# A change to a kernel

A Trainium2 kernel in raw Bass. Each change is traced through the code before it is run; then its result is given, and at the end why.

## The inputs

From the reference program:

~~~python
D_MODEL = 2048
BATCH = 1
SEQ = 512
DEPTH = 1
ATTN_HEADS = 8
ATTN_QK_DIM = 64
ATTN_V_DIM = 2 * ATTN_QK_DIM
ATTN_QK_WIDTH = ATTN_HEADS * 2 * ATTN_QK_DIM
ATTN_WIDTH = ATTN_HEADS * ATTN_V_DIM
Q_BLOCK = 128
MLSTM_HEADS = 4
MLSTM_QK_DIM = 128
MLSTM_V_DIM = 256
MLSTM_QK_WIDTH = MLSTM_HEADS * MLSTM_QK_DIM
MLSTM_WIDTH = MLSTM_HEADS * MLSTM_V_DIM
CONV_WIDTH = 4
CHUNK = 64
N_MEM = 256
CROSS_HEADS = 4
CROSS_HEAD_DIM = 128
CROSS_WIDTH = CROSS_HEADS * CROSS_HEAD_DIM
D_FF = 4 * D_MODEL
EPS = 1e-6
IN_WIDTHS = (ATTN_QK_WIDTH, ATTN_QK_WIDTH, ATTN_WIDTH, 2 * MLSTM_QK_WIDTH, MLSTM_WIDTH, MLSTM_WIDTH, MLSTM_HEADS, MLSTM_HEADS, D_MODEL, D_MODEL)
IN_WIDTH = sum(IN_WIDTHS)
kernel_name = "hybrid_diffattn_mlstm_gated_block"
_drawn_inputs = setup_inputs
def setup_inputs(seed: int = 0) -> dict:
    key = jax.random.key(seed)
    ks = iter(jax.random.split(key, 40))
    f32 = jnp.float32
    def normal(shape, scale):
        return jax.random.normal(next(ks), shape, f32) * scale
    def gain(shape):
        return 1.0 + normal(shape, 0.02)
    L = DEPTH
    return {
        "x": normal((BATCH, SEQ, D_MODEL), 1.0),
        "mem": normal((BATCH, N_MEM, D_MODEL), 1.0),
        "norm_mix": gain((L, D_MODEL)),
        "w_in": normal((L, D_MODEL, IN_WIDTH), D_MODEL ** -0.5),
        "b_igate": normal((L, MLSTM_HEADS), 0.1),
        "b_fgate": jnp.broadcast_to(jnp.linspace(3.0, 6.0, MLSTM_HEADS, dtype=f32), (L, MLSTM_HEADS)) + normal((L, MLSTM_HEADS), 0.1),
        "conv_w": normal((L, CONV_WIDTH, 2 * MLSTM_QK_WIDTH), CONV_WIDTH ** -0.5),
        "conv_b": normal((L, 2 * MLSTM_QK_WIDTH), 0.02),
        "lam_q1": normal((L, ATTN_QK_DIM), 0.1),
        "lam_k1": normal((L, ATTN_QK_DIM), 0.1),
        "lam_q2": normal((L, ATTN_QK_DIM), 0.1),
        "lam_k2": normal((L, ATTN_QK_DIM), 0.1),
        "attn_norm": gain((L, ATTN_V_DIM)),
        "mlstm_norm": gain((L, MLSTM_WIDTH)),
        "w_attn_br": normal((L, ATTN_WIDTH, D_MODEL), ATTN_WIDTH ** -0.5),
        "w_mlstm_br": normal((L, MLSTM_WIDTH, D_MODEL), MLSTM_WIDTH ** -0.5),
        "w_out": normal((L, D_MODEL, D_MODEL), D_MODEL ** -0.5),
        "norm_cross": gain((L, D_MODEL)),
        "norm_mem": gain((L, D_MODEL)),
        "w_cq": normal((L, D_MODEL, CROSS_WIDTH), D_MODEL ** -0.5),
        "w_ckv": normal((L, D_MODEL, 2 * CROSS_WIDTH), D_MODEL ** -0.5),
        "w_co": normal((L, CROSS_WIDTH, D_MODEL), CROSS_WIDTH ** -0.5),
        "norm_mlp": gain((L, D_MODEL)),
        "w_up": normal((L, D_MODEL, D_FF), D_MODEL ** -0.5),
        "w_down": normal((L, D_FF, D_MODEL), D_FF ** -0.5),
        "norm_final": gain((D_MODEL,)),
    }
def setup_inputs(seed=0):
    import zlib
    import numpy as np
    out = dict(_drawn_inputs(seed))
    spreads = {}
    factors = {'norm_mix': 3.127,
     'b_igate': 64.0,
     'conv_b': 8.0,
     'lam_k1': 8.0,
     'lam_q2': 8.0,
     'attn_norm': 7.312,
     'mlstm_norm': 8.0,
     'norm_cross': 8.0,
     'norm_mem': 8.0,
     'norm_mlp': 9.848,
     'norm_final': 7.45}
    for name, (base, spread) in spreads.items():
        noise = np.random.default_rng([zlib.crc32(name.encode()), seed]).standard_normal(out[name].shape)
        drawn = base * np.exp(spread * noise) if base else spread * noise
        out[name] = __import__('jax').numpy.asarray(drawn.astype(out[name].dtype))
    for name, factor in factors.items():
        out[name] = (out[name] * factor).astype(out[name].dtype)
    return out
~~~

## The kernel

This version passes the check below. Parts that the changes do not touch are left out, as marked.

~~~python
import math
from contextlib import ExitStack
import numpy as np
import concourse.bass as bass
from concourse import mybir
F32 = mybir.dt.float32
F32R = mybir.dt.float32r
ACT = mybir.ActivationFunctionType
ALU = mybir.AluOpType
AX = mybir.AxisListType.X
P = 128
SEQ = 512
D = 2048
NT = SEQ // P
KD = D // P
# ... lines 16 to 26 left out
BLK = 512
# ... lines 28 to 35 left out
B_ABR, B_MBR, B_OUT, B_CQ, B_CO, B_FF = 18, 22, 26, 30, 31, 35
# ... lines 37 to 39 left out
UP_FRESH = ("P1", "P2", "P7")
UNITS = 14
RING = 4
N_UP = 16
N_BLOCKS = 32
OPERANDS = ("P1", "P4", "P2", "P5", "P6", "P7", "P3")
OPERANDS_Q7 = ("P1", "P4", "P2", "P5", "C12", "P6", "P7", "P3")
OPERAND_POS = {"P1": 4, "P4": 4, "P2": 5, "P5": 8, "C12": 9, "P6": 10, "P7": 11, "P3": 12}
SUM_POS = {"S1": 6, "S2": 7, "S3": 10, "S4": 11}
# ... lines 49 to 54 stand in the diff
SUM_STORES = (2, 4, 2)
SUM_LOADS = ((5, 5), (3, 0))
class Wide_no:
    def __init__(self, i, loads):
        self.turn, self.first, self.rows, self.opens, self.loaded = 0, i, i % 2, i % 2 == 0, 16 * (loads + i % 2 + 1)
    def units(self, i):
        return UNITS * self.first + i
# ... lines 62 to 67 left out
class Block_no:
    def __init__(self, turn, per, first):
        self.turn, self.per, self.first = turn, per, first
    def of(self, n, i=0):
        return self.turn * (self.per * n) + (self.first * n + i)
# ... lines 73 to 75 left out
    def units(self, i):
        return self.of(UNITS, UNITS * N_WIDE + i)
# ... lines 78 to 81 left out
    def loads(self):
        return self.of(16, 512 + 16)
    def next(self, by=1):
        return Block_no(self.turn, self.per, self.first + by)
def operand_list(b):
    return OPERANDS_Q7 if isinstance(b.turn, int) and b.of(1) >= N_UP - 2 else OPERANDS
def operands_before(b, name):
    extra = 1 if isinstance(b.turn, int) and b.of(1) == N_UP - 1 else 0
# ... lines 90 to 95 stand in the diff
def stage_before(b, name):
    i = operand_list(b).index(name)
    per = (3, 2, 2)[i % STAGES]
    extra = 1 if isinstance(b.turn, int) and b.of(1) == N_UP - 1 and i % STAGES == 1 else 0
    return b.of(per, extra + i // STAGES)
def uses_before(blk, m):
    return blk - (1 if m >= 2 and blk >= 2 else 0)
# ... lines 103 to 106 left out
        self.eng, self.sem, self.n, self.turn = eng, sem, 0, 0
# ... lines 108 to 111 left out
def hybrid_layer(nc, x, mem, norm_mix, w_in, b_igate, b_fgate, conv_w, conv_b, lam_q1, lam_k1, lam_q2, lam_k2,
# ... lines 113 to 115 left out
    KB = 1024
    NG = NT * MH
    def at(name, offset, shape, dt=F32):
        return nc.alloc_sbuf_tensor_at(name, shape, dt, offset=int(offset))
# ... lines 120 to 159 left out
    RAW = cursor[0]
# ... lines 161 to 164 left out
    A = RAW + 64 * KB
# ... lines 166 to 193 left out
    S = R2 + 32 * KB + 256
# ... lines 195 to 218 left out
    cqT = at("cqT", S + 2 * KB, [P, CH, SEQ])
    probT = [at("probT0", S + 10 * KB, [P, SEQ]), at("probT1", R + 24 * KB, [P, SEQ])]
    fhi = [at(f"fhi{s}", RAW + (32 + 4 * s) * KB, [P, 2 * BLK], F32R) for s in range(RING)]
    flo = [at(f"flo{s}", RAW + (48 + 4 * s) * KB, [P, 2 * BLK], F32R) for s in range(RING)]
    flat = [at(f"flat{s}", RAW + s * 8 * KB, [P, 4 * BLK]) for s in range(4)]
    assert mix_end - mix_start >= 4 * KB
    mix = [at("mix0", mix_start, [P, 2 * BLK]), at("mix1", S + 18 * KB, [P, 2 * BLK])]
# ... lines 226 to 237 stand in the diff
    c11 = (c11_0, c11_1)
    operand_tile = {"P4": c22, "P2": c21, "C12": c12, "P5": s1, "P6": s2, "P7": c12, "P3": c21}
    x_half = [at("x_half0", S + 2 * KB, [P, 2, D]), at("x_half1", R + 16 * KB, [P, 2, D])]
    SIDE_AT = ({"P1": A, "P2": A + 8 * KB, "P6": A + 32 * KB, "P7": A + 40 * KB, "P5": R, "P4": R + 8 * KB, "P3": A + 16 * KB},
               {"P1": A + 24 * KB, "P2": A + 48 * KB, "P6": A + 56 * KB, "P7": R2, "P5": R2 + 8 * KB, "P4": R2 + 16 * KB,
                "P3": R2 + 24 * KB})
    sides = [{n: at(f"side_{n}_{i}", SIDE_AT[i][n], [P, 2, 4, 256], F32R) for n in PRODUCTS} for i in range(2)]
    side_c12 = at("side_c12", A + 32 * KB, [P, 2, 4, 256], F32R)
    gain_f = at("gain_f", A, [P, D])
    junk_l = [at(f"junk_l{m}", A + (8 + 4 * m) * KB, [P, D // 2]) for m in range(NT)]
    junk_r = [at(f"junk_r{i}", (A + (40 + 2 * i) * KB) if i < 4 else R + 2 * (i - 4) * KB, [P, BLK]) for i in range(2 * NT)]
    sum_place = [at(f"sum_place{i}", (R, R + 8 * KB, R2 + 16 * KB, R + 16 * KB)[i], [P, 2, 4, 256], F32R) for i in range(4)]
    sum_f = [at(f"sum_f{i}", (R, R + 8 * KB, R2 + 16 * KB)[i] + 4 * KB, [P, 4, 256]) for i in range(3)]
    wide_mix = [[at(f"wide_mix{i}_{u}", (R2, R)[i] + (24 + 4 * u) * KB, [P, 2 * BLK]) for u in range(2)] for i in range(2)]
    CK = S + 14 * KB
# ... lines 253 to 260 stand in the diff
    hid_dram = nc.dram_tensor("hid_scratch", [8, 8, P, 2, 2, BLK], F32).ap()
    sem = nc.alloc_semaphore
    vec_loaded, if_loaded, fin_loaded = (
        sem(n) for n in ("vec_loaded", "if_loaded", "fin_loaded"))
    mo_loaded = sem("mo_loaded")
    x_again = [sem(f"x_again{j}") for j in range(4)]
# ... lines 267 to 275 left out
    bank_free = [sem(f"bank_free{m}") for m in range(4)]
# ... lines 277 to 302 left out
    x2_sq, x2T_full, x2T_hi, x3_sq, f_stat, f_rs_ok = (
        sem(n) for n in ("x2_sq", "x2T_full", "x2T_hi", "x3_sq", "f_stat", "f_rs_ok"))
    x_part = sem("x_part")
# ... lines 306 to 309 left out
    unit_hi, unit_lo, unit_used, act_read, dve_read, hid_ready, sum_ready, side_hi, side_lo, mix_w_ready, pair_free = (
        sem(n) for n in ("unit_hi", "unit_lo", "unit_used", "act_read", "dve_read", "hid_ready", "sum_ready", "side_hi",
                         "side_lo", "mix_w_ready", "pair_free"))
    def wait_bank(eng, blk, m, n_last, turn=0, per=4, last_bank=3):
# ... lines 314 to 317 left out
    def freed(blk, m, turn=0):
        return turn + (uses_before(blk, m) + 1)
    def score_bank(h, half):
        return (acc if h % 2 else aux)[half]
    def x_parts(name):
        return X_PARTS.index(name) + 1
    def bank_pair(s, name):
        i = PRODUCTS.index(name) % 2
# ... lines 326 to 333 stand in the diff
        return part.rearrange("p (k n) -> p k n", k=2 if down else 4)
    def piece_of(slot, half, down):
        n = BLK if down else 256
        return tiles(flat[slot][:], down)[:, :, n * half:n * (half + 1)]
    def operand_source(b, name):
        return c11[b.first % 2] if name == "P1" else operand_tile[name]
    UP_SLOT = {"P1": (0, 0), "P2": (1, 0), "P7": (0, 0), "P5": (0, 1), "P4": (1, 1)}
    DOWN_SLOT = {"P1": (0, 0), "P2": (1, 0), "P7": (0, 1), "P5": (0, 0), "P4": (1, 0), "P3": (1, 1)}
# ... lines 342 to 378 left out
    def cols(k, n=P):
        return slice(k * n, (k + 1) * n)
# ... lines 381 to 383 left out
    def _(sp):
        def load(n, slot, src, turn=0, per=0):
# ... lines 386 to 410 left out
        def load_wide(slot, b, first_column, ready, count):
            k = 8 * (slot // 2) + 4 * b.rows + 2 * (slot % 2)
            sp.wait_ge(ready, count)
            sp.dma_start(tiles(flat[slot][:], True), w_in_v[:, k:k + 2, first_column:first_column + 2 * BLK]).then_inc(raw_loaded[slot], 16)
        def load_sum(rows, name, p, used):
            sp.wait_ge(unit_used, used)
# ... lines 417 to 433 left out
        for g, lo in enumerate((9, 10, 13, 14)):
            sp.wait_ge(unit_lo, values_1.units(lo))
# ... lines 436 to 440 left out
        sp.dma_start(place_at(0), sums_at(0, "P6")).then_inc(place_loaded(0), 16)
        sp.dma_start(place_at(1), sums_at(0, "P7")).then_inc(place_loaded(1), 16)
# ... lines 443 to 445 left out
        sp.dma_start(place_at(3), sums_at(0, "P5")).then_inc(place_loaded(3), 16)
# ... lines 447 to 455 left out
        for g, lo in enumerate((9, 10, 13, 14)):
            sp.wait_ge(unit_lo, state_values_1.units(lo))
# ... lines 458 to 461 left out
        def gate_tile(k):
            if 2 <= k < KD + 2:
                sp.wait_ge(bank_free[(k - 2) % 4], freed(B_ABR + (k - 2) // 4, (k - 2) % 4))
            elif k >= KD + 2:
                sp.wait_ge(ys_ready, k - 1 - KD)
            sp.dma_start(gate_in[k % 2][:], gates_dram[k // 4, :, cols(k % 4, SEQ)]).then_inc(gate_loaded[k % 2], 16)
        def residual(j):
            sp.dma_start(xs[:, :, cols(j, BLK)], x_v[:, :, cols(j, BLK)]).then_inc(x_again[j], 16)
# ... lines 470 to 476 left out
        for j in range(1, 8):
# ... lines 478 to 480 left out
            if j == 6:
                sp.wait_ge(hm_lo, KD // 2)
# ... lines 483 to 507 left out
        def load_side(i, q, name, used=None):
            src = hid_dram[q, PRODUCTS.index(name)].rearrange("q p h a n -> p (q h a n)")
            if used is not None:
                sp.wait_ge(unit_used, used)
            sp.dma_start(sides[i][name][:].bitcast(F32).rearrange("p h k n -> p (h k n)"), src).then_inc(side_loaded[i][PRODUCTS.index(name) // 4], 16)
# ... lines 513 to 533 left out
        first = Block_no(0, 2, 0)
        for slot in range(4):
            load_up(slot, first, lo_ready, G_FF - 3 + slot)
            for j in {2: (0,), 3: (1, 2, 3)}.get(slot, ()):
                for m in range(4):
                    sp.wait_ge(bank_free[m], freed(B_CO + j, m))
                sp.dma_start(x2_dram[:, :, cols(j, BLK)], xs[:, :, cols(j, BLK)]).then_inc(x2_stored, 16)
# ... lines 541 to 639 left out
    def _(act):
        step = Steps(act, act_step)
        def split(n, turn=0, per=0):
# ... lines 643 to 665 left out
        def evac(blk, m, n_last, dst, src, turn=0, last_bank=3):
# ... lines 667 to 681 left out
        for first, count, src in ((V_MIX, 16, norm_mix), (V_MEM, 16, norm_mem), (V_CROSS, 16, norm_cross),
                                  (V_MLP, 16, norm_mlp), (V_CB, 8, conv_b), (V_ATT, 1, attn_norm), (V_ML, 8, mlstm_norm)):
# ... lines 684 to 711 left out
        def score_operands_hi(h, first=False):
# ... lines 713 to 761 left out
                    wide_copy(first, {5: "P1", 9: "P6", 11: "P7"}[n], tile)
# ... lines 763 to 765 left out
                    wide_copy(first, "P3", tile)
                unit_split_hi(second, n, True)
        wide_hi(values_0, values_1, 2, value_tile)
        act.wait_ge(unit_used, values_1.units(12))
        split(G_K)
        act.wait_ge(unit_used, values_1.units(UNITS))
        for j in range(2):
            for g in range(4):
                split(G_K + 4 * j + g + 1)
                if j and g == 0:
                    act.wait_ge(bank_free[0], freed(B_K, 0))
# ... lines 777 to 780 left out
        nc.scalar.activation(wif_parts[:, :, 0:2 * MH], wif_raw[:], ACT.Copy).then_inc(wif_hi_ok, 1)
        def gate_evac(blk, m, n_last, turn):
            wait_bank(act, blk, m, n_last, turn)
            nc.scalar.activation(gate_out[:, m, :], acc[m][:], ACT.Tanh, scale=0.5).then_inc(bank_free[m], 1)
        def gate_store(blk, turn, first):
            act.wait_ge(bank_free[3], freed(blk, 3, turn))
            act.dma_start(gates_dram[ds(turn + first, 1)].rearrange("a p n -> p (a n)"),
                          gate_out[:].rearrange("p k t -> p (k t)")).then_inc(gate_stored, 16)
        def attention_head(h, first=False, last=False):
            for g in range(NT):
                n, done = (g + 1) * P, h * NT + (g + 1)
                act.wait_ge(max_ready, done)
# ... lines 793 to 809 left out
                act.wait_ge(mixT_full, done)
                nc.scalar.activation(wmixT[:, 0:n], aux[2][:, 0:n], ACT.Copy).then_inc(mixT_ready, 1)
                if g == 3:
                    gate_evac(B_GATE, 1, G_GATE + 3, h)
                act.wait_ge(att_full, done)
# ... lines 815 to 819 left out
        attention_head(0, first=True)
# ... lines 821 to 827 left out
        nc.scalar.activation(ifT[:], aux[0][0:4 * MH, :], ACT.Copy).then_inc(ifT_ready, 1)
        wide_hi(state_values_0, state_values_1, RING, state_value_tile)
        act.wait_ge(unit_used, state_values_1.units(12))
        split(G_MQK)
        act.wait_ge(unit_used, state_values_1.units(UNITS))
        def silu_exponential(k):
            act.wait_ge(bank_free[k % 4], freed(B_MQK + k // 4, k % 4))
# ... lines 835 to 838 left out
        for j in range(2):
            for g in range(4):
# ... lines 841 to 845 left out
                if j == 0:
                    for k in (2 * g, 2 * g + 1):
                        nc.scalar.activation(br_hi[:, k, :], aqT[:, k, :], ACT.Copy).then_inc(att_hi, 1)
# ... lines 849 to 871 left out
        for m in range(4):
            nc.scalar.activation(moT[:, 4 + m, :], acc[m][:], ACT.Tanh, scale=0.5).then_inc(bank_free[m], 1)
# ... lines 874 to 884 left out
        def output_hi(k):
            act.wait_ge(hm_ready, 2 * (NG - MH + k // 2 + 1))
            nc.scalar.activation(br_hi[:, k, :], hmT[:, k, :], ACT.Copy).then_inc(hm_hi, 1)
# ... lines 888 to 902 left out
        for j in range(4):
            for g in range(2):
                split(G_MBR + 2 * j + g + 1)
            for k in range(4 * j, 4 * j + 4):
                act.wait_ge(ys_ready, k + 1)
                nc.scalar.activation(act_hi[:, k, :], ysum[k % 2][:], ACT.Copy).then_inc(y_hi, 1)
        def squares(blk, m, j, done, before, turn=0):
            act.wait_ge(bank_free[m], freed(blk, m, turn))
            if before is not None:
                act.wait_ge(done, before)
            nc.scalar.activation(junk[:], xs[:, m, cols(j, BLK)], ACT.Square, accum_out=x_sums[:, m, j:j + 1]).then_inc(done, 1)
# ... lines 914 to 942 left out
        for h in range(CH):
            act.wait_ge(cT_full, 2 * h + 1)
            nc.scalar.activation(probT[0][:], aux[2][:], ACT.Copy).then_inc(cT_act, 1)
# ... lines 946 to 950 left out
            nc.scalar.activation(coT_hi[:, h, :], acc[2 + h % 2][:], ACT.Copy).then_inc(co_hi, 1)
        def mlp_input(k):
            kk, bank = k % 8, aux[k % 4][:].rearrange("p (t n) -> p t n", t=2)
            act.wait_ge(x2T_full, k + 1)
            gain = vec[:, V_MLP + k:V_MLP + k + 1]
            if k < 8:
                nc.scalar.activation(b11_hi[:, kk, :], bank[:, 0], ACT.Identity, scale=gain)
                nc.scalar.activation(x_top[:, kk], bank, ACT.Identity, scale=gain).then_inc(x2T_hi, 1)
            else:
                nc.scalar.activation(x_low[:, :, 0, kk, :], bank, ACT.Identity, scale=gain)
                nc.scalar.activation(x_low_f[:, :, 1, kk, :], bank, ACT.Identity, scale=gain).then_inc(x2T_hi, 1)
        block0 = Block_no(0, 2, 0)
        for j in range(4):
# ... lines 964 to 974 left out
            squares(B_CO + j, 3, j, x2_sq, 4 * j + 3)
        act.wait_ge(granule_used, G_FF)
        unit_split_hi(block0, 2, False)
        unit_split_hi(block0, 3, False)
        for k in range(12, KD):
            mlp_input(k)
        act.wait_ge(x_part, x_parts("T2 b"))
        nc.scalar.activation(t2_hi[:], x_top[:, :, 0], ACT.Copy).then_inc(x2T_hi, 1)
# ... lines 983 to 1006 stand in the diff
            if name in ("P1", "P4", "P2", "C12"):
                act.wait_ge(hid_ready, b.of(8, 2 * ("P1", "P4", "P2", "C12").index(name) + 2))
            else:
                act.wait_ge(sum_ready, b.of(4, 8 + ("P5", "P6", "P7", "P3").index(name) + 1))
            st = stage(b, name)
            if not b.opens or operand_list(b).index(name) >= STAGES:
                act.wait_ge(stage_stored[st], 16 * SUM_STORES[st] + stage_before(b, name) * 16)
            nc.scalar.activation(staged[st][:, 0], operand_source(b, name)[:], ACT.Copy).then_inc(side_hi, 1)
        def store_operand(b, name):
            i = 7 if name == "C12" else PRODUCTS.index(name)
            dst = hid_dram[ds(b.turn * (b.per // 2) + b.first // 2, 1), i, :, :, b.first % 2, :].rearrange("q p h n -> p (q h) n")
            act.wait_ge(side_lo, operands_before(b, name) + 1)
            act.dma_start(dst, staged[stage(b, name)][:].bitcast(F32)).then_inc(stage_stored[stage(b, name)], 16)
        def operands_at(b, n):
            for name in operand_list(b):
                if OPERAND_POS[name] == n - 1:
                    store_operand(b, name)
            if n == 0:
# ... lines 1025 to 1030 stand in the diff
                    operand_hi(b, name)
        def up_block(b):
            first = isinstance(b.turn, int) and b.of(1) == 0
            for n in range(UNITS):
                if n in (5, 9, 11):
                    product_read(b, {5: "P1", 9: "P6", 11: "P7"}[n])
                if not first or n >= RING:
                    unit_split_hi(b, n, False)
                if first and n == 5:
                    nc.scalar.activation(t1_hi[:], t1_f[:], ACT.Copy).then_inc(x2T_hi, 1)
                if first and n == 6:
                    act.wait_ge(x_part, x_parts("P6 lo"))
                    nc.scalar.activation(x_top_r[:, :, 0], x_top[:, :, 1], ACT.Copy).then_inc(x2T_hi, 1)
# ... lines 1044 to 1067 left out
        for n in range(8):
            act.wait_ge(raw_loaded[2 * (n // 4) + n % 2], last.loads())
            act.wait_ge(unit_used, last.units(n - RING + 1))
            nc.scalar.activation(tiles(fhi[ring(last, n)][:], True), plain_source(n), ACT.Copy).then_inc(unit_hi, 1)
# ... lines 1072 to 1075 left out
        def left_scale(m):
# ... lines 1077 to 1079 left out
            nc.scalar.activation(left, left, ACT.Copy, scale=f_rs[:, m:m + 1]).then_inc(out_left, 1)
# ... lines 1081 to 1089 left out
    def _(dve):
        step = Steps(dve, dve_step)
        def split(n, turn=0, per=0):
# ... lines 1093 to 1116 left out
        def transposed_lo(k, hi_ok, bank, dst, hi, gain, done):
            dve.wait_ge(hi_ok, k + 1)
            nc.vector.scalar_tensor_tensor(out=dst, in0=bank, scalar=vec[:, gain + k:gain + k + 1], in1=hi.bitcast(F32),
                                           op0=ALU.mult, op1=ALU.subtract).then_inc(done, 1)
# ... lines 1121 to 1149 left out
        for m in range(4):
            wait_bank(dve, B_CKV, m, G_CKV + 3)
            nc.vector.tensor_tensor(ckT[:, m, :], acc[m][:, 0:MEM], rs_row[:], ALU.mult).then_inc(bank_free[m], 1)
# ... lines 1153 to 1162 left out
        nc.vector.tensor_scalar(lam_s[0:1, 1:2], lam_s[0:1, 0:1], -LAM_INIT, None, ALU.add).then_inc(lam_val, 1)
# ... lines 1164 to 1173 left out
        def x_sum(rows, name):
            f, f1, f2 = sum_f[SUM_PLACE[name]], sum_f[SUM_PLACE["P5"]], sum_f[SUM_PLACE["P6"]]
            done = 4 * (1 - rows) + SUM_ORDER.index(name)
            def hi(row, half):
                return x_quarter(act_hi, rows, row, half).bitcast(F32)
            def lo(row, half):
# ... lines 1180 to 1187 left out
            if done:
                dve.wait_ge(sum_ready, done)
# ... lines 1190 to 1193 left out
        def x_sum_lo(rows, name):
            p = SUM_PLACE[name]
            dve.wait_ge(side_hi, 4 * (1 - rows) + SUM_ORDER.index(name) + 1)
            nc.vector.tensor_tensor(sum_place[p][:, 1], sum_f[p][:], sum_place[p][:, 0].bitcast(F32), ALU.subtract).then_inc(side_lo, 1)
        def wide_land(b, name, tile):
            half, side_ = LAND[name]
            i = PRODUCTS.index(name)
            dve.wait_ge(unit_used, b.units(2 * i + 2))
# ... lines 1202 to 1206 left out
        dve.wait_ge(xT_hi_ok, KD)
        dve.wait_ge(xT_lo_ok, KD)
# ... lines 1209 to 1235 left out
                            wide_land(b, {7: "P2", 13: "P5"}[n], tile)
                    else:
                        if n == 1:
                            wide_land(first, "P4", tile)
# ... lines 1240 to 1245 left out
            wide_land(second, "P4", tile)
            split(next_granule)
            wide_land(second, "P3", tile)
# ... lines 1249 to 1270 left out
        def attention_head(h, last=False):
            step.turn = h * steps_per_head
            step(nc.vector.tensor_scalar(alibi[:], alibi[:], 0.5, None, ALU.mult))
            for g in range(NT):
                n, done = (g + 1) * P, h * NT + (g + 1)
# ... lines 1276 to 1391 left out
        def unit_first(u):
# ... lines 1393 to 1395 left out
            nc.vector.tensor_tensor(ew[:], aux[0][:, 0:P], above[:], ALU.add).then_inc(masked_ready, 1)
# ... lines 1397 to 1402 left out
        def unit_second(u):
# ... lines 1404 to 1418 left out
            elif u < NG - MH:
                nc.vector.scalar_tensor_tensor(out=state[:, h, :], in0=state[:, h, :], scalar=weight[:, 3, u:u + 1],
                                               in1=aux[3][:, 0:MV + 1], op0=ALU.mult, op1=ALU.add).then_inc(c_ready, 1)
# ... lines 1422 to 1433 left out
        def attention_part(j, m):
# ... lines 1435 to 1437 left out
            nc.vector.scalar_tensor_tensor(out=y1T[:, k, :], in0=gate_in[k % 2][:], scalar=1.0, in1=acc[m][:],
                                           op0=ALU.add, op1=ALU.mult).then_inc(bank_free[m], 1)
# ... lines 1440 to 1442 left out
        def output_gate(half):
# ... lines 1444 to 1446 left out
            else:
                dve.wait_ge(bank_free[3], freed(B_MO + 1, 3))
# ... lines 1449 to 1482 left out
        for j in range(4):
            for g in range(2):
                split(G_MBR + 2 * j + g + 1)
            for m in range(4):
                k = 4 * j + m
                dve.wait_ge(gate_loaded[k % 2], ((KD + k) // 2 + 1) * 16)
                wait_bank(dve, B_MBR + j, m, G_MBR + 2 * j + 1)
                nc.vector.scalar_tensor_tensor(out=ysum[k % 2][:], in0=gate_in[k % 2][:], scalar=1.0, in1=acc[m][:],
                                               op0=ALU.add, op1=ALU.mult).then_inc(bank_free[m], 1)
                dve.wait_ge(bank_free[m], freed(B_MBR + j, m))
                nc.vector.tensor_tensor(ysum[k % 2][:], ysum[k % 2][:], y1T[:, k, :], ALU.add).then_inc(ys_ready, 1)
# ... lines 1494 to 1498 left out
        for j in range(4):
# ... lines 1500 to 1504 left out
            for m in range(4):
# ... lines 1506 to 1510 left out
                nc.vector.scalar_tensor_tensor(out=xs[:, m, cols(j, BLK)], in0=acc[m][:], scalar=0.5,
                                               in1=xs[:, m, cols(j, BLK)], op0=ALU.mult, op1=ALU.add).then_inc(bank_free[m], 1)
# ... lines 1513 to 1539 left out
        def cross_output_lo(h):
            dve.wait_ge(co_hi, h + 1)
            nc.vector.tensor_tensor(coT_lo[:, h, :], acc[2 + h % 2][:], coT_hi[:, h, :].bitcast(F32), ALU.subtract).then_inc(co_lo, 1)
# ... lines 1543 to 1562 left out
        def top_inputs(g):
            k = slice(4 * g, 4 * g + 4)
            dve.wait_ge(x2T_hi, 4 * g + 4)
            nc.vector.tensor_tensor(b11_lo[:, k], x_top[:, k, 0], b11_hi[:, k].bitcast(F32), ALU.subtract).then_inc(x_part, 1)
            input_sum(g, "T1").then_inc(x_part, 1)
        def low_sums(g):
            dve.wait_ge(x2T_hi, 8 + 4 * g + 4)
# ... lines 1570 to 1579 left out
        def sum_lo(i, out, source, hi):
            dve.wait_ge(x2T_hi, KD + i)
            nc.vector.tensor_tensor(out, source, hi.bitcast(F32), ALU.subtract).then_inc(x_part, 1)
        block0 = Block_no(0, 2, 0)
        for j in range(4):
# ... lines 1585 to 1589 left out
            for m in range(4):
                wait_bank(dve, B_CO + j, m, G_CO + j)
                nc.vector.tensor_tensor(xs[:, m, cols(j, BLK)], acc[m][:], xs[:, m, cols(j, BLK)], ALU.add).then_inc(bank_free[m], 1)
# ... lines 1593 to 1600 left out
        def mlp_scale():
            dve.wait_ge(x2_sq, 16)
            step(nc.vector.reduce_sum(m_sum[:], x_sums[:], AX))
            step(nc.vector.tensor_scalar(m_var[:], m_sum[:], 1.0 / D, EPS, ALU.mult, ALU.add))
            step(nc.vector.reciprocal(m_inv[:], m_var[:]))
        low_sums(1)
        low_lo(0, 1)
        weight_sum(block0, "a1", False)
        weight_sum(block0, "b1", False)
        sum_lo(1, t2_lo[:], x_top[:, :, 0], t2_hi[:])
# ... lines 1611 to 1623 stand in the diff
                dve.wait_ge(hid_ready, b.of(8, 8))
            else:
                dve.wait_ge(sum_ready, b.of(4, 8 + k))
            first = c11[b.first % 2]
            out, p, q, op = ((s1, c12, c22, ALU.add), (s2, s1, first, ALU.subtract), (c12, first, c12, ALU.subtract),
                             (c21, c21, s2, ALU.subtract))[k]
            nc.vector.tensor_tensor(out[:], p[:], q[:], op).then_inc(sum_ready, 1)
        def operand_lo(b, name):
            st = stage(b, name)
            dve.wait_ge(side_hi, operands_before(b, name) + 1)
            nc.vector.tensor_tensor(staged[st][:, 1], operand_source(b, name)[:], staged[st][:, 0].bitcast(F32),
                                    ALU.subtract).then_inc(side_lo, 1)
# ... lines 1636 to 1641 stand in the diff
                    feature_sum(b, name)
            for name in operand_list(b):
                if OPERAND_POS[name] == n:
                    operand_lo(b, name)
        def up_block(b):
            first = isinstance(b.turn, int) and b.of(1) == 0
            for n in range(UNITS):
# ... lines 1649 to 1668 left out
        def land(b, name):
            half, side_ = LAND[name]
            d, i = b.first - N_UP, PRODUCTS.index(name)
            dve.wait_ge(unit_used, b.units(2 * i + 2))
# ... lines 1673 to 1731 left out
        for m in range(NT):
            dve.wait_ge(z_full, m + 1)
            for j in range(2):
                nc.vector.scalar_tensor_tensor(out=tile_cols(m, 2 + j), in0=z_bank(m, j)[:], scalar=m_inv[:, m:m + 1],
                                               in1=tile_cols(m, 2 + j), op0=ALU.mult, op1=ALU.add).then_inc(z_landed, 1)
# ... lines 1737 to 1746 left out
    def _(pe):
        def product(blk, n, granules, operands, turn=0, blk_per=1, n_per=0, banks=4, width=BLK, hooks=None, inputs=None,
                    tile_input=None):
            hooks = hooks or {}
            for g in range(granules):
# ... lines 1752 to 1758 left out
                for m in range(banks):
                    if g == 0 and blk + m > 0 and uses_before(blk, m) > 0:
                        pe.wait_ge(bank_free[m], turn * blk_per + uses_before(blk, m))
# ... lines 1762 to 1798 left out
        def memory_scales():
            pe.wait_ge(rs_diag_ok, MT)
            pe.wait_ge(pool_const, 2)
            pe.wait_ge(memT_hi_ok, KD - 3)
            pe.wait_ge(memT_lo_ok, KD - 3)
# ... lines 1804 to 1824 left out
        pe.wait_ge(xT_hi_ok, KD)
        pe.wait_ge(xT_lo_ok, KD)
# ... lines 1827 to 1831 left out
        def wide_unit(b, n, bank_ready, sum_loads):
# ... lines 1833 to 1836 left out
            if u == 0:
# ... lines 1838 to 1844 left out
                elif name == "P6":
                    pe.wait_ge(side_lo, 8)
# ... lines 1847 to 1852 left out
            w_hi, w_lo = (f[ring(b, n)][:].rearrange("p (k n) -> p k n", k=2) for f in (fhi, flo))
            for m, bank in enumerate(pair):
                for i in range(2):
                    k = 2 * u + i
                    nc.tensor.matmul(bank[:], a_hi[:, k, cols(m)], w_hi[:, i, :], start=k == 0 and name in FRESH, stop=False,
                                     skip_group_check=True)
                    nc.tensor.matmul(bank[:], a_hi[:, k, cols(m)], w_lo[:, i, :], start=False, stop=False,
                                     skip_group_check=True)
                    ins = nc.tensor.matmul(bank[:], a_lo[:, k, cols(m)], w_hi[:, i, :], start=False, stop=k == 3,
                                           skip_group_check=True)
            ins.then_inc(unit_used, 1)
        def queries_out(p):
            for m in (2 * p, 2 * p + 1):
                pe.wait_ge(bank_free[m], freed(B_Q + 1, m))
# ... lines 1867 to 1939 left out
        def gates_out(p):
            for m in (2 * p, 2 * p + 1):
                pe.wait_ge(bank_free[m], freed(B_GATE + HEADS - 1, m))
# ... lines 1943 to 1999 left out
        def waits(hi, lo, turn=0, per=0):
            def inputs(g):
                pe.wait_ge(hi, turn * per + GR * (g + 1))
                pe.wait_ge(lo, turn * per + GR * (g + 1))
# ... lines 2004 to 2009 left out
        def residual_transposes(k, blk, full, hi, lo):
            def piece():
                for m in range(4):
                    pe.wait_ge(bank_free[m], freed(blk + k // 4, m))
                if k >= 4:
                    pe.wait_ge(hi, k - 3)
                    if lo:
                        pe.wait_ge(lo, k - 3)
# ... lines 2018 to 2023 left out
        def cross_scores(h):
            pe.wait_ge(bank_free[h], freed(B_CQ, h))
            if h == 0:
                pe.wait_ge(x1T_lo, KD)
            if h == 1:
                pe.wait_ge(bank_free[0], freed(B_CQ, 0))
# ... lines 2030 to 2040 left out
        for h in range(CH):
# ... lines 2042 to 2053 left out
            nc.tensor.matmul(acc[2 + h % 2][:], cv[:, 1, cols(h)], probT[1][:], start=False, stop=True).then_inc(co_full, 1)
# ... lines 2055 to 2062 left out
        for j in range(4):
            hooks = x2_tiles(j - 1) if j else {}
            product(B_CO + j, G_CO + j, 1, tokens(coT_hi, coT_lo), hooks=hooks, tile_input=None if j else head_output)
        def up_unit(b, n, hooks=None):
            first = isinstance(b.turn, int) and b.of(1) == 0
            name, u = PRODUCTS[n // 2], n % 2
            pe.wait_ge(unit_lo, b.units(n + 1))
# ... lines 2070 to 2097 stand in the diff
                    ins.then_inc(unit_used, 1)
                for piece in (hooks or {}).get(m, ()):
                    piece()
        def down_unit(b, n):
            name, u, d = PRODUCTS[n // 2], n % 2, b.first - N_UP
            i_ = (d // 2) % 2
            pe.wait_ge(unit_lo, b.units(n + 1))
            if u == 0:
                if d % 2 == 0 and name in ("P1", "P5"):
                    h, loads = (0, 4) if name == "P1" else (1, 3)
# ... lines 2108 to 2115 stand in the diff
            w_hi, w_lo = (f[ring(b, n)][:].rearrange("p (k n) -> p k n", k=2) for f in (fhi, flo))
            for m, bank in enumerate(bank_pair(d % 2, name)):
                for i in range(2):
                    k = 2 * u + i
                    nc.tensor.matmul(bank[:], a_hi[:, k, cols(m)], w_hi[:, i, :], start=k == 0 and name in FRESH, stop=False,
                                     skip_group_check=True)
                    nc.tensor.matmul(bank[:], a_hi[:, k, cols(m)], w_lo[:, i, :], start=False, stop=False,
                                     skip_group_check=True)
                    ins = nc.tensor.matmul(bank[:], a_lo[:, k, cols(m)], w_hi[:, i, :], start=False, stop=k == 3,
                                           skip_group_check=True)
            ins.then_inc(unit_used, 1)
# ... lines 2127 to 2129 left out
        def plain_step(m, j, n, k0):
            w_hi, w_lo = (f[ring(last, n)][:].rearrange("p (k n) -> p k n", k=2) for f in (fhi, flo))
            for i in range(2):
                a_hi, a_lo = plain_side(m, k0 + i)
                bank = z_bank(m, j)[:]
# ... lines 2135 to 2159 left out
        for n in range(4):
# ... lines 2161 to 2166 left out
            ins.then_inc(unit_used, 1)
# ... lines 2168 to 2190 left out
~~~

## The check

Each version is built for the chip and then run in the instruction-level simulator with its race detector on. The run must end, and the outputs must be finite and agree with the reference within bounds. A version can fail by a data race, a semaphore race, a deadlock, NaN or inf, wrong values, a read of memory that it has not written, or a refusal by the build. The simulator fills memory that was never written with NaN and refuses most reads of bytes that still belong to an earlier tile.

## Change 1, to the kernel above

~~~diff
--- before.py
+++ after.py
@@ -49,6 +49,8 @@
 UP_MIX_POS = {0: "a0", 1: "b0", 2: "a1", 3: "b1", 5: "c0", 6: "c1", 8: "d0", 9: "d1"}
 DOWN_MIX_POS = {0: "a0", 1: "b0", 2: "a1", 3: "b1", 4: "c0", 5: "c1", 7: "d0", 8: "d1"}
 STAGES = 3
+MERGED = ("P2", "P3", "P4", "P5")
+READS = ("C11 h", "C11", "C22 h", "C22", "C21 h", "C21", "C12")
 N_WIDE = 4
 SUM_PLACE = {"P5": 2, "P6": 0, "P3": 1, "P7": 1}
 SUM_ORDER = ("P5", "P6", "P3", "P7")
@@ -90,6 +92,8 @@
     return b.of(7, 8 + extra + operand_list(b).index(name))
 def operands_until(b, by):
     return 8 + b.of(7, 1 - 7 * by + 7 if isinstance(b.turn, int) and b.of(1) == N_UP - 1 and by == 1 else 7 - 7 * by)
+def reads(b, name, by=0):
+    return b.of(len(READS), READS.index(name) + 1 - len(READS) * by)
 def stage(b, name):
     return operand_list(b).index(name) % STAGES
 STAGE_TOTAL = tuple((N_UP - 2) * n + 2 * len(OPERANDS_Q7[i::STAGES]) for i, n in enumerate((3, 2, 2)))
@@ -226,12 +230,14 @@
     b11_hi, b11_lo = (at(f"b11_{n}", A + 8 * i * KB, [P, 8, 256], F32R) for i, n in enumerate(("hi", "lo")))
     x_low, x_low_f = (at(n, A + 32 * KB, [P, 2, 2, 8, 256], dt) for n, dt in (("x_low", F32R), ("x_low_f", F32)))
     x_top, x_top_r = (at(n, R + 16 * KB, [P, 8, 2, 256], dt) for n, dt in (("x_top", F32), ("x_top_r", F32R)))
-    t1_hi, t1_lo = (at(f"t1_{n}", S + (2 + 8 * i) * KB, [P, 8, 256], F32R) for i, n in enumerate(("hi", "lo")))
+    t1, t3 = at("t1", S + 2 * KB, [P, 2, 8, 256], F32R), at("t3", A + 16 * KB, [P, 2, 8, 256], F32R)
+    t1_hi, t1_lo, t3_hi, t3_lo = t1[:, 0], t1[:, 1], t3[:, 0], t3[:, 1]
     t2_hi, t2_lo = (at(f"t2_{n}", R + 8 * i * KB, [P, 8, 256], F32R) for i, n in enumerate(("hi", "lo")))
-    t3_hi, t3_lo = (at(f"t3_{n}", A + (16 + 8 * i) * KB, [P, 8, 256], F32R) for i, n in enumerate(("hi", "lo")))
     t1_f, t3_f = at("t1_f", S + 10 * KB, [P, 8, 256]), at("t3_f", A + 24 * KB, [P, 8, 256])
     x_operand = {"P1": (b11_hi, b11_lo), "P2": (x_low[:, 0, 0], x_low[:, 0, 1]), "P3": (x_low[:, 1, 0], x_low[:, 1, 1]),
                  "P7": (t3_hi, t3_lo), "P6": (t2_hi, t2_lo), "P5": (t1_hi, t1_lo), "P4": (x_top_r[:, :, 0], x_top_r[:, :, 1])}
+    x_both = {"P2": lambda k: x_low[:, 0, :, k], "P3": lambda k: x_low[:, 1, :, k], "P4": lambda k: x_top_r[:, k],
+              "P5": lambda k: t1[:, :, k], "P7": lambda k: t3[:, :, k]}
     staged = [at(f"staged{i}", R2 + 4 * i * KB, [P, 2, BLK], F32R) for i in range(STAGES)]
     c11_0, c11_1, c21, c22, c12, s1, s2, xc1, xc2, xv1 = (at(n, R2 + (12 + 2 * i) * KB, [P, BLK]) for i, n in enumerate(
         ("c11_0", "c11_1", "c21", "c22", "c12", "s1", "s2", "xc1", "xc2", "xv1")))
@@ -253,8 +259,10 @@
     ckT = at("ckT", CK, [P, CH, MEM])
     cv = at("cv", CK + 4 * KB, [P, MT, CH * P])
     assert 3648 + MH * (MV + 1) * 4 <= 9 * KB
-    acc = [nc.alloc_psum_tensor(f"acc{m}", [P, BLK], F32) for m in range(4)]
-    aux = [nc.alloc_psum_tensor(f"aux{m}", [P, BLK], F32) for m in range(4)]
+    acc_pair = [nc.alloc_psum_tensor(f"acc{m}", [P, 2, BLK], F32) for m in range(2)]
+    aux_pair = [nc.alloc_psum_tensor(f"aux{m}", [P, 2, BLK], F32) for m in range(2)]
+    acc = [acc_pair[m // 2][:, m % 2] for m in range(4)]
+    aux = [aux_pair[m // 2][:, m % 2] for m in range(4)]
     gates_dram = nc.dram_tensor("gates_scratch", [9, P, 4 * SEQ], F32).ap()
     x2_dram = nc.dram_tensor("x2_scratch", [P, NT, D], F32).ap()
     sums_dram = nc.dram_tensor("sums_scratch", [2, 4, P, 2, 4, 256], F32).ap()
@@ -326,8 +334,14 @@
         return (aux[2:4], aux[0:2])[i] if s == 0 else (acc[0:2], acc[2:4])[i]
     def up_bank(b, name):
         if name in ("P7", "P4"):
-            return acc[3]
-        return acc[2] if name == "P2" else acc[b.first % 2]
+            return aux_pair[0]
+        return aux_pair[1] if name == "P2" else acc_pair[b.first % 2]
+    def up_result(b, name):
+        return up_bank(b, name)[:, :, 0:256]
+    def up_low(b, name):
+        return up_bank(b, name)[:, :, 256:512]
+    def in_halves(t):
+        return t[:].rearrange("p (m n) -> p m n", m=2)
     def ring(b, n):
         return (UNITS * b.first + n) % RING
     def tiles(part, down):
@@ -983,24 +997,20 @@
         act.wait_ge(x_part, x_parts("T3 b"))
         nc.scalar.activation(t3_hi[:], t3_f[:], ACT.Copy).then_inc(x2T_hi, 1)
         def product_read(b, name):
-            k = ("P1", "P6", "P7").index(name)
+            k = ("P1", "P6", "P7", "P3").index(name)
             act.wait_ge(unit_used, b.units(2 * PRODUCTS.index(name) + 2))
             if isinstance(b.turn, int) and b.of(1) == 0:
                 if k == 0:
                     act.wait_ge(x2_stored, 64)
+            elif k == 3:
+                act.wait_ge(side_lo, b.of(7, 8))
             else:
-                act.wait_ge(dve_read, b.of(3, (1, 3, 2)[k] - 3))
-            nc.scalar.activation((xc1, xc2, xv1)[k][:], up_bank(b, name)[:], ACT.Copy).then_inc(act_read, 1)
+                act.wait_ge(dve_read, reads(b, ("C11 h", "C21 h", "C22 h")[k], 1))
+            nc.scalar.activation(in_halves((xc1, xc2, xv1, c12)[k]), up_result(b, name), ACT.Copy).then_inc(act_read, 1)
         def feature(b, k):
             c = (c11[b.first % 2], c22, c21, c12)[k]
-            if k < 3:
-                act.wait_ge(dve_read, b.of(3, k + 1))
-                nc.scalar.activation(c[:], c[:], ACT.Relu).then_inc(hid_ready, 1)
-            else:
-                act.wait_ge(unit_used, b.units(UNITS))
-                if not isinstance(b.turn, int) or b.of(1):
-                    act.wait_ge(side_lo, b.of(7, 8))
-                nc.scalar.activation(c[:], up_bank(b, "P3")[:], ACT.Relu).then_inc(hid_ready, 1)
+            act.wait_ge(dve_read, reads(b, ("C11", "C22", "C21", "C12")[k]))
+            nc.scalar.activation(c[:], c[:], ACT.Relu).then_inc(hid_ready, 1)
             act.wait_ge(hid_ready, b.of(8, 2 * k + 1))
             nc.scalar.activation(c[:], c[:], ACT.Square).then_inc(hid_ready, 1)
         def operand_hi(b, name):
@@ -1025,6 +1035,8 @@
                 feature(b, 1)
             if n == 3:
                 feature(b, 2)
+                product_read(b, "P3")
+            if n == 5:
                 feature(b, 3)
             for name in operand_list(b):
                 if OPERAND_POS[name] == n:
@@ -1611,13 +1623,17 @@
         sum_lo(2, t3_lo[:], t3_f[:], t3_hi[:])
         def hidden(b, name):
             k = ("C11", "C22", "C21").index(name)
-            done, bank, add, c = (("P2", up_bank(b, "P2"), xc1, c11[b.first % 2]), ("P5", up_bank(b, "P5"), xv1, c22),
-                                  ("P4", up_bank(b, "P4"), xc2, c21))[k]
+            done, add, c = (("P2", xc1, c11[b.first % 2]), ("P5", xv1, c22), ("P4", xc2, c21))[k]
             dve.wait_ge(unit_used, b.units(2 * PRODUCTS.index(done) + 2))
-            dve.wait_ge(act_read, b.of(3, (1, 3, 2)[k]))
+            dve.wait_ge(act_read, b.of(4, (1, 3, 2)[k]))
             if not isinstance(b.turn, int) or b.of(1) > (k == 0):
                 dve.wait_ge(side_lo, operands_until(b, 2 if k == 0 else 1))
-            nc.vector.tensor_tensor(c[:], bank[:], add[:], ALU.add).then_inc(dve_read, 1)
+            nc.vector.tensor_tensor(in_halves(c), up_result(b, done), in_halves(add), ALU.add).then_inc(dve_read, 1)
+            dve.wait_ge(dve_read, reads(b, name + " h"))
+            nc.vector.tensor_tensor(in_halves(c), up_low(b, done), in_halves(c), ALU.add).then_inc(dve_read, 1)
+        def last_hidden(b):
+            dve.wait_ge(act_read, b.of(4, 4))
+            nc.vector.tensor_tensor(in_halves(c12), up_low(b, "P3"), in_halves(c12), ALU.add).then_inc(dve_read, 1)
         def feature_sum(b, name):
             k = ("S1", "S2", "S3", "S4").index(name)
             if k == 0:
@@ -1636,6 +1652,8 @@
         def before_unit(b, n):
             if n == 1:
                 hidden(b, "C21")
+            if n == 4:
+                last_hidden(b)
         def behind_unit(b, n):
             for name in ("S1", "S2", "S3", "S4"):
                 if SUM_POS[name] == n:
@@ -2070,28 +2088,32 @@
             if u == 0:
                 if name == "P1":
                     if first:
-                        pe.wait_ge(bank_free[0], freed(B_CO + 3, 0))
+                        for m in range(2):
+                            pe.wait_ge(bank_free[m], freed(B_CO + 3, m))
                     elif not isinstance(b.turn, int) or b.of(1) > 1:
                         pe.wait_ge(hid_ready, b.of(8, -16 + 7))
                 elif name == "P2" and not first:
-                    pe.wait_ge(dve_read, b.of(3, -3 + 1))
+                    pe.wait_ge(dve_read, reads(b, "C11", 1))
                 elif name == "P7" and not first:
-                    pe.wait_ge(dve_read, b.of(3, -3 + 3))
+                    pe.wait_ge(dve_read, reads(b, "C21", 1))
                 elif name in ("P6", "P5", "P4"):
-                    pe.wait_ge(act_read, b.of(3, ("P6", "P5", "P4").index(name) + 1))
+                    pe.wait_ge(act_read, b.of(4, ("P6", "P5", "P4").index(name) + 1))
                 elif name == "P3":
-                    pe.wait_ge(dve_read, b.of(3, 2))
+                    pe.wait_ge(dve_read, reads(b, "C22"))
             if first:
                 pe.wait_ge(x_part, x_parts(f"{name} lo" + (" " + "ab"[u] if name in ("P1", "P2", "P3") else "")))
             x_hi, x_lo = x_operand[name]
             w_hi, w_lo = (f[ring(b, n)][:].rearrange("p (k n) -> p k n", k=4) for f in (fhi, flo))
             for m in range(2):
-                bank = up_bank(b, name)[:, 256 * m:256 * (m + 1)]
+                bank, both = up_bank(b, name)[:, m, 0:256], up_bank(b, name)[:, m].rearrange("p (h n) -> p h n", h=2)
                 for i in range(4):
                     k = 4 * u + i
-                    nc.tensor.matmul(bank, w_hi[:, i, cols(m)], x_hi[:, k, :], start=name in UP_FRESH and n % 2 == 0 and m == 0 and i == 0,
-                                     stop=False, skip_group_check=True)
-                    nc.tensor.matmul(bank, w_hi[:, i, cols(m)], x_lo[:, k, :], start=False, stop=False, skip_group_check=True)
+                    fresh = name in UP_FRESH and u == 0 and i == 0
+                    if name in MERGED:
+                        nc.tensor.matmul(both, w_hi[:, i, cols(m)], x_both[name](k), start=fresh, stop=False, skip_group_check=True)
+                    else:
+                        nc.tensor.matmul(bank, w_hi[:, i, cols(m)], x_hi[:, k, :], start=fresh, stop=False, skip_group_check=True)
+                        nc.tensor.matmul(bank, w_hi[:, i, cols(m)], x_lo[:, k, :], start=False, stop=False, skip_group_check=True)
                     ins = nc.tensor.matmul(bank, w_lo[:, i, cols(m)], x_hi[:, k, :], start=False, stop=u == 1 and i == 3,
                                            skip_group_check=True)
                 if m == 1:
@@ -2108,8 +2130,10 @@
                     pe.wait_ge(side_loaded[i_][h], b.turn * (b.per * 4 * loads) + (SUM_LOADS[i_][h] * 16 + (d // 4 + 1) * 16 * loads))
                 p = PRODUCTS.index(name)
                 if isinstance(b.turn, int) and b.of(1) == N_UP + 1 and p < 2:
-                    pe.wait_ge(dve_read, 3 * N_UP)
+                    pe.wait_ge(dve_read, len(READS) * N_UP)
                     pe.wait_ge(hid_ready, 8 * N_UP - 1)
+                if isinstance(b.turn, int) and b.of(1) == N_UP and p < 2:
+                    pe.wait_ge(dve_read, len(READS) * (N_UP - 1) + READS.index(("C11", "C21")[p]) + 1)
                 if p >= 2:
                     pe.wait_ge(pair_free, b.pairs(p - 1))
             a_hi, a_lo = sides[i_][name][:, 0], sides[i_][name][:, 1]
~~~

### Trace

1. Inventory in diff order.
- Constants `MERGED` and `READS` are added; `reads(b, name, by)` counts 7 `dve_read` per block.
- `t1` and `t3` become joint hi/lo tiles; `x_both` gives `[P, 2, 256]` moving operands.
- PSUM becomes four two-bank tensors; `acc[m]` and `aux[m]` become views.
- `up_bank`: P1/P6/P5/P3 use `acc_pair[b % 2]`, P2 uses `aux_pair[1]`, P7/P4 use `aux_pair[0]`.
- ACT: a fourth `product_read` (P3 to `c12`), and the Relu of `feature` waits only on `dve_read`. P3 is read at n == 3, feature 3 runs at n == 5.
- DVE: `hidden` makes two adds; `last_hidden` runs at n == 4.
- PE `up_unit`: new waits and merged matmuls. PE `down_unit`: new waits for blocks 16 and 17.

2. Addresses. `t1` spans S+2 KB to S+18 KB, the same bytes as the old `t1_hi` and `t1_lo` (8 KB each). `t3` spans A+16 to A+32 KB, also the old pair. `t1_f` at S+10 KB still lies under `t1_lo`, exactly as its old address did. PSUM totals 2·2+2·2 = 8 banks, 16 KiB per partition. It fits, and the bank order is unchanged.

3. Does a merged matmul cross a bank? `both` is `up_bank[:, m]` viewed as 2×256 fp32, which is 512 columns or 2 KiB. `x_low[:, 0, :, k]` and `t1[:, :, k]` are `[P, 2, 256]`. The shapes agree and the output is one bank. The ACT and DVE reads span two banks as `[P, 2, 256]`; all are fp32, with one PSUM input per DVE add. These are legal.

4. Do the start flags leave correct sums? The reads at 5, 9 and 11 with RING 4 fit the product order P1, P2, P6, P7, P5, P4, P3. P1 has `fresh` on u=0, i=0 for each m, so each bank's bits are cleared once; the PSUM page of the Trainium skill gives the whole 2 KiB bank as the zero region. P1 and P6 write columns 0:256. P5 is merged: its high half adds, its low half 256:512 finds bits clear and overwrites. P3 then adds to both. C12 = high + low after P3, right.
`xv1` takes only `up_result(P7)`. Does it lose P7's hi·lo term? P7 is not in `MERGED`, so all three terms are in 0:256. P4 is merged into that pair, and its low half overwrites cleared bits. C22 takes P5 high + xv1, then P5 low. The arithmetic closes.

5. Counts on ACT and DVE. Block b's `act_read` values are P1 4b+1, P6 4b+2, P7 4b+3, P3 4b+4, with P3 read at n == 3 of the next block and the next P1 at n == 5. DVE order: C11 h 7b+1, C11 7b+2, C22 7b+4, C21 h at next n == 1 7b+5, C21 7b+6, C12 at n == 4 7b+7. `reads` gives those numbers. For b=1, P1's read waits for `reads(b, "C11 h", 1)` = 1, the last reader of `xc1`. For b=15 it waits for 99, which is 98+1. The second add waits for its own first add, so the DVE read-after-write is covered.

6. Is `c12` overwritten early? P3's `product_read` waits `side_lo` ≥ 7b+8. Block b-1's P7 operand gives 7(b-1)+8+5+1 = 7b+7, already below. At b=15, block 14 uses `OPERANDS_Q7`, where P7 has index 6: 98+8+6+1 = 113, and the wait is 105+8 = 113. Covered. Block 0 has no earlier operand. Feature 3 waits for C12, then raises `hid_ready` to 8b+8; S1 at position 6 follows feature 3 at 5.

7. Bank reuse later on. P1 of b waits `hid_ready` 8(b-2)+7, the Relu after C12, which follows the last reads of the acc pair. P2 of b=1 waits `dve_read` 2; P7 waits 6; P3 waits 7b+4; P6, P5, P4 wait 4b+1, 4b+2, 4b+3. Down block 16 (d=0) uses aux[2:4] for p=0 and aux[0:2] for p=1, with waits 105+2 and 105+6. Block 17 uses the acc pairs after 112 and 127. All are covered, and `last_hidden` at n == 4 of block 16 needs only unit 13 and the ACT read at n == 3, so no cycle appears.

8. Block 0 in the new banks. Who last touched `aux`? `mlp_input(k)` on ACT reads `aux[k % 4]`: k=14 is aux[2], k=15 is aux[3], and their completions are `x2T_hi` 15 and 16. Before the change P2 and P7 of block 0 wrote acc[2] and acc[3], which these transposes never touch. Now P2 at n=2 writes both aux[2] and aux[3].
What does unit 2 wait for when `first`? Only `pe.wait_ge(unit_lo, b.units(3))` and `x_part` "P2 lo a". The branch `elif name == "P2" and not first` adds nothing, and P1's `bank_free` loop covers acc[0] and acc[1] only.

9. Does `unit_lo` imply `x2T_hi` 16? ACT issues `unit_split_hi(block0, 2, False)` and the split of 3 before `for k in range(12, KD): mlp_input(k)`. The hi half is therefore earlier than the reads. On DVE, after `def mlp_scale` the printed sequence is `low_sums(1)`, `low_lo(0, 1)`, two weight sums, then the `sum_lo` calls; no split of unit 2 stands there, so it comes before `low_sums(1)`, whose wait `8 + 4 * g + 4` = 16 is the first for tiles 14 and 15.

10. Does "P2 lo a" imply it? u=0 needs kk 0..3, written from k=8..11, ready at `x2T_hi` 12. `low_lo(0, 1)` yields the b half; `low_lo(0, 0)` is not among the lines after `low_sums(1)`, so it lies in left-out lines before it. Its count does not depend on 16.

11. Does PE get it from the transposes? `residual_transposes(k)` waits `hi` ≥ k-3, so k=15 waits 12 only. That shows tile 11 read, not tiles 14 and 15. The call sites for 12..15 are left out; `up_unit` has a `hooks` argument, and whether the calls sit in units 0 and 1 or before them, no printed wait follows on their reads. So PE can run the first P2 matmul into aux[2] with `start` while ACT still reads tile 14, and m=1 can hit aux[3] during tile 15. P7 at n=6 writes aux[0:2] after "P2 lo b", which follows 16, so that one is covered.

12. Weighing. Sums, counts, shapes and later reuse close. The open place is block 0's P2 writing aux[2] and aux[3] against ACT's reads of tiles 14 and 15: a same-bank TensorE write against a ScalarE read without a printed order, where only a left-out line could add one. The likeliest failure is therefore a data race, with a pass possible if a left-out wait orders them.

Verdict before the run: it fails with a data race (chance of passing: 35 in 100).

### Result

The version failed with a data race.

~~~text
PsumBankConflict: PSUM bank conflict (core 0): PE WRITE(aux1) and the earlier Activation READ(aux1) both use PSUM bank 6, partitions 0-31, and nothing orders them: the earlier instruction is Activation instruction #681 and engine PE is only synchronized with Activation instructions through #674.
Prior Instruction I-2604 : ACT Activation out=[dt.float32@x_low_f_201_set+3584:[[8192, 128], [4096, 2], [1, 256]]] in=[dt.float32@aux1_set:[[1024, 128], [1, 512]], 0, dt.float32@vec_51_set+62:[[128, 128], [1, 1]], 0] func=ActivationFunctionType.Identity  update:S[x2T_hi]++1
Current Instruction I-12884 :  PE Matmult wait:S[x_part]>=8 out=[dt.float32@aux1_set:[[1024, 128], [1, 512]]] in=[dt.float32r@x_low_200_set:[[8192, 128], [2048, 2], [1, 256]], dt.float32r@fhi2_186_set:[[1024, 128], [1, 128]]] start_tensor_calc=True stop_tensor_calc=False tile_size=(128, 128) tile_position=(0, 0) 
~~~

## Trying a fix

Step 8 names this fault. The message's ACT read is of bank 6, `aux1` at offset 0, so `aux[2]`; its output at `x_low_f`+3584 is 2048+6·256, tile 14. The PE write has only `x_part` >= 8. Unit 2 of block 0 needs `x2T_hi` >= 16, which also covers tile 15.

~~~diff
--- before.py
+++ after.py
@@ -2093,6 +2093,9 @@
                     elif not isinstance(b.turn, int) or b.of(1) > 1:
                         pe.wait_ge(hid_ready, b.of(8, -16 + 7))
-                elif name == "P2" and not first:
-                    pe.wait_ge(dve_read, reads(b, "C11", 1))
+                elif name == "P2":
+                    if first:
+                        pe.wait_ge(x2T_hi, KD)
+                    else:
+                        pe.wait_ge(dve_read, reads(b, "C11", 1))
                 elif name == "P7" and not first:
                     pe.wait_ge(dve_read, reads(b, "C21", 1))
~~~

ACT raises `x2T_hi` to 16 only after its reads of tiles 14 and 15, so both P2 banks are free; P7's pair, read for tiles 12 and 13, is covered too. Later increments come from ACT as well, ordered after the counted ones. The wait would deadlock only if a transpose stood behind unit 2 on PE; the reported earlier read of tile 14 makes that unlikely. A later fault hidden by this one is the larger risk. Chance of passing: 83 in 100.

The patched version passed the check.

The run confirms that a PE wait for `x2T_hi` 16 orders P2 and does not deadlock; the patched version was not run on a chip. "has only `x_part` >= 8" is too narrow: the unit also waits for `unit_lo`. The patch cures the fault. It orders a little more than the `aux[2]` matmuls need, since they now also wait for tile 15. No other printed place needs mending.

## Why change 1 failed

The rule against two engines in one bank and quadrant at once comes from the PSUM page of the Trainium skill. If the accesses overlap on a chip, that page gives `PSUM_COLLISION` and mostly wrong read data. Before the change P2 wrote `acc[2]`, which the transposes read by `mlp_input` do not use, so `not first` could leave block 0 without a wait for those reads.

The trace in hindsight. The forecast before the run was right. Steps 8 and 11 decided it and hold: `not first` leaves P2 with no wait on the new banks, and the last transpose waits for 15 - 3 = 12 tiles. Steps 9 and 10 rest partly on left-out lines, namely the DVE splits, the first `low_lo` and the definition of `X_PARTS`, and step 11 left the transpose call sites open. The message settles that none of these orders the tile 14 read before P2. The tile 15 pair in `aux[3]` is likely but not named. The patched version passed, so the run showed no second fault.

To carry over. When a product moves to other PSUM banks, look in its first block for the previous user of each new bank, and where that user is another engine, check that a wait, direct or through a chain of waits, covers its last read or write, especially where the reuse wait is guarded by `not first`.
